# A change to a kernel

A Trainium2 kernel in raw Bass. Each change is traced through the code before it is run; then its result is given, and at the end why.

## The inputs

From the reference program:

~~~python
D_MODEL = 1024
BATCH = 1
SEQ = 256
DEPTH = 1
FOURIER_GROUPS = 4
FOURIER_GROUP_DIM = 128
D_FOURIER = FOURIER_GROUPS * FOURIER_GROUP_DIM
D_CONV = D_MODEL
CONV_WIDTH = 3
N_BRANCHES = 2
D_IN_PROJ = D_FOURIER + 3 * D_CONV + N_BRANCHES * D_MODEL
N_EXPERTS = 16
EC_CAPACITY = 2
D_EXPERT = 2048
N_MOD = 6
RMS_EPS = 1e-6
PLE_DIM = 256
HEAD_DIM = 64
DIFF_HEADS = 4
DIFF_QK = 2 * HEAD_DIM
DIFF_V = 2 * HEAD_DIM
DIFF_WIDTH = DIFF_HEADS * DIFF_V
DIL_HEADS = 8
DIL_WIDTH = DIL_HEADS * HEAD_DIM
DIL_PATTERNS = ((128, 1), (512, 4), (2048, 16))
MIX_WIDTH = DIFF_WIDTH + DIL_WIDTH
Q_BLOCK = 128
NORM_EPS = 1e-6
MASK_VALUE = -1e30
IN_SPLIT_SIZES = (
    DIFF_HEADS * DIFF_QK,
    DIFF_HEADS * DIFF_QK,
    DIFF_WIDTH,
    DIL_WIDTH,
    DIL_WIDTH,
    DIL_WIDTH,
    MIX_WIDTH,
)
IN_WIDTH = sum(IN_SPLIT_SIZES)
IN_SPLIT_IDX = tuple(int(v) for v in np.cumsum(IN_SPLIT_SIZES)[:-1])
_drawn_inputs = setup_inputs
def setup_inputs(seed=0):
    out = dict(first_inputs(seed))
    for name, value in second_inputs(seed + 1).items():
        if name != "x":
            out[name + "_2"] = value
    return out
def setup_inputs(seed=0):
    import zlib
    import numpy as np
    out = dict(_drawn_inputs(seed))
    spreads = {}
    factors = {'b_ada': 2.724,
     'g_norm_mix': 6.513,
     'b_gate': 8.0,
     'g_norm_moe': 8.0,
     'b_router': 8.0,
     'g_final': 2.761,
     'mix_norm_g_2': 4.783,
     'diff_q_norm_g_2': 8.0,
     'diff_k_norm_g_2': 8.0,
     'lambda_q1_2': 4.313,
     'lambda_k1_2': 3.138,
     'lambda_k2_2': 2.794,
     'diff_sub_norm_g_2': 8.0,
     'dil_q_norm_g_2': 8.0,
     'dil_k_norm_g_2': 8.0,
     'ple_norm_g_2': 8.0}
    for name, (base, spread) in spreads.items():
        noise = np.random.default_rng([zlib.crc32(name.encode()), seed]).standard_normal(out[name].shape)
        drawn = base * np.exp(spread * noise) if base else spread * noise
        out[name] = __import__('jax').numpy.asarray(drawn.astype(out[name].dtype))
    for name, factor in factors.items():
        out[name] = (out[name] * factor).astype(out[name].dtype)
    return out
~~~

## The kernel

This version passes the check below. Parts that the changes do not touch are left out, as marked.

~~~python
from contextlib import ExitStack
import numpy as np
import concourse.bass as bass
from concourse import mybir
F32 = mybir.dt.float32
F32R = mybir.dt.float32r
ALU = mybir.AluOpType
ACT = mybir.ActivationFunctionType
AX = mybir.AxisListType
P = 128
SEQ, D = 256, 1024
TT = SEQ // P
KD = D // P
BANK = 512
DF = 512
FG = DF // P
NE, CAP, DE = 16, 32, 2048
SLOT = 2048
RING = 16
# ... lines 20 to 24 left out
HALF = BANK // 2
FREQ = SEQ // 2 + 1
HEAD_SLOTS = ADA0 + WIN + ADA1 + ADA2 + WF + WCO + WO
EXPERT_SLOTS = 24
HEAD_PARTS, HEAD_RING = 4, RING - 4
# ... lines 30 to 33 left out
C_C, C_GMIX, C_GMOE, C_MIX2, C_PLE, C_BADA, C_BGATE, C_CONV = 0, 8, 16, 24, 32, 40, 88, 104
# ... lines 35 to 63 left out
ROWS_UNITS = ("fourier_in", "q_diff", "k_diff", "v_diff", "q_dil", "k_dil", "v_dil")
# ... lines 65 to 69 left out
IN2_CHUNK = {"q_diff": 0, "k_diff": 1, "v_diff": 2, "q_dil": 3, "k_dil": 4, "v_dil": 5, "z0": 6, "z1": 7}
WO_COLUMNS = (0, 2, 1, 3)
MIX_BANK = ((0, 2), (1, 3), (4, 5), (6, 7))
TURN_BANK = ((0, 0), (1, 1), (2, 2), (3, 0))
X_MIXED = 2 * WO
def build(nc, t, out):
    ctx = ExitStack()
    with ctx:
        def sem(name):
            return ctx.enter_context(nc.semaphore(name))
        BASE = 16512
        ring = nc.alloc_sbuf_tensor_at("ring", [P, RING, SLOT], F32, offset=BASE)
        ring_r = [nc.alloc_sbuf_tensor_at(f"ring_r{p}", [P, SLOT], F32R, offset=BASE + p * SLOT * 4) for p in range(RING)]
        psum = ctx.enter_context(nc.psum_tensor("psum", [P, 8, BANK], F32))
# ... lines 84 to 86 left out
        def own(n):
            at = top[0]
            top[0] += -(-n // 8) * 8
            return arena[:, at:at + n]
        def shaped(ap, **dims):
            names = list(dims)
            return ap.rearrange(f"p ({' '.join(names)}) -> p {' '.join(names)}", **dims)
# ... lines 94 to 96 left out
        xr = shaped(xr_flat, t=TT, d=D)
# ... lines 98 to 101 left out
        ident, slot_no = small[:, 0:P], small[:, P:P + CAP]
        ones = own(P)
        col = own(P)
        gain = own(16)
        mix_gain = own(KD)
# ... lines 107 to 114 left out
        half_sum = shaped(own(8)[:, 0:4], n=2, t=TT)
# ... lines 116 to 121 left out
        cat_at = top[0]
# ... lines 123 to 125 left out
        gfin = own(D)
# ... lines 127 to 130 left out
        def arena_at(at):
            return BASE + (RING * SLOT + at) * 4
# ... lines 133 to 135 left out
        ht_hi, ht_lo = parts("ht_hi", ht_at, KD), parts("ht_lo", stage + 7688, KD)
# ... lines 137 to 157 left out
        xt = shaped(xr_flat, k=KD, s=SEQ)
# ... lines 159 to 163 left out
        gwt = shaped(area(8712, 256), t=TT, m=P)
# ... lines 165 to 170 left out
        wr_shift = shaped(soft_flat, k=KD, e=NE)
        logit, prob, slot_of = (shaped(soft_flat[:, 32 * n:32 * n + 32], t=TT, e=NE) for n in (0, 1, 3))
# ... lines 173 to 179 stand in the diff
        pick = shaped(ht_flat[:, 0:1024], t=TT, e=NE, s=CAP)
        pick_flat = shaped(ht_flat[:, 0:1024], t=TT, n=NE * CAP)
        weigh = shaped(ht_flat[:, 1024:2048], t=TT, e=NE, s=CAP)
        weigh_flat = shaped(ht_flat[:, 1024:2048], t=TT, n=NE * CAP)
        s0_flat, wt_flat = area(0, 2048), area(2048, 2048)
        xg = shaped(s0_flat, t=TT, d=D)
# ... lines 186 to 200 left out
        def bank(b, **dims):
            return shaped(psum[:, b, :], **dims) if dims else psum[:, b, :]
# ... lines 203 to 206 left out
        dft_loaded, side_loaded, bias_loaded = (sem(n) for n in ("dft_loaded", "side_loaded", "bias_loaded"))
        router_loaded, gate_bias_loaded = sem("router_loaded"), sem("gate_bias_loaded")
        loaded = [sem(f"slot{p}_loaded") for p in range(RING)] + [sem(f"extra{p}_loaded") for p in range(2 * EXTRA)]
        slot_used = sem("slot_used")
        memset_done = sem("memset_done")
        hi_ready, lo_ready = sem("hi_ready"), sem("lo_ready")
# ... lines 213 to 218 left out
        ada_weighted, ada_added, ada_summed = sem("ada_slots_weighted"), sem("ada_slots_added"), sem("ada_partitions_summed")
        squared, mean_ready, root_ready, scale_ready, xr_ready = (sem(n) for n in ("squared", "mean_ready", "root_ready", "scale_ready", "xr_ready"))
# ... lines 221 to 227 stand in the diff
        first_ready, second_ready = sem("first_ready"), sem("second_ready")
        free = [sem(f"head_bank{b}_read") for b in range(4)]
# ... lines 230 to 238 left out
        y_ready, scattered = sem("y_ready"), sem("scattered")
# ... lines 240 to 250 left out
        def columns(w, n, first=0):
            return [rows_of(w, ((first + i) * HALF, (first + i + 1) * HALF), 0, KD) for i in range(n)]
        def row_halves(w, chunk):
            return [rows_of(w, (chunk * BANK, (chunk + 1) * BANK), FG * i, FG) for i in range(2)]
        w_ada, w_in, w_in2 = t["w_ada"][0], t["w_in"][0], t["w_in_2"][0]
        ada = [[rows_of(w_ada, (b * SLOT, (b + 1) * SLOT), k, 1) for k in range(KD)] for b in range(3)]
        head_stream = list(ada[0])
        first_slot = {f"ada0_{k}": k for k in range(KD)}
        for u, (name, _) in enumerate(HEAD_UNITS):
# ... lines 260 to 268 left out
            elif name in ("yb0", "yb1"):
                head_stream += row_halves(t["w_conv_out"][0], int(name[2]))
        first_slot["w_o"] = len(head_stream)
        head_stream += [columns(t["w_o"][0], 1, c)[0] for c in WO_COLUMNS]
        assert len(head_stream) == HEAD_SLOTS
        tail_stream = []
# ... lines 275 to 281 stand in the diff
        tail_stream += columns(t["w_ple_gate_2"][0], 4)
        def head_position(s):
# ... lines 284 to 295 left out
        def place(s):
            if s < HEAD_SLOTS:
                return head_position(s)
            if s < FIRST_TAIL:
                return expert_place(s - HEAD_SLOTS)
            return TAIL_START + (s - FIRST_TAIL) % TAIL_RING
# ... lines 302 to 313 left out
        def arrived(eng, s):
            p, n = landing[s]
            eng.wait_ge(loaded[p], 16 * n)
# ... lines 317 to 319 left out
        split_no = {s: n for n, s in enumerate(head_split + tail_split)}
        part_place = {s: HEAD_RING + n % HEAD_PARTS for n, s in enumerate(head_split)}
        part_place |= {s: tail_parts[n % TAIL_PARTS] for n, s in enumerate(tail_split)}
        part_before = {s: head_split[n - HEAD_PARTS] for n, s in enumerate(head_split) if n >= HEAD_PARTS}
# ... lines 324 to 351 left out
        def reads_before(sems, u):
            return u // 2 + (1 if sems is free else 0)
# ... lines 354 to 360 stand in the diff
        ada_adds_before = {(b, k): (KD - 1) * (b - 1) + k for b, k in ada_steps}
        ada_slot = {first_slot[f"ada{b}_{k}"]: (b, k) for b, k in ada_steps}
# ... lines 363 to 384 left out
        def _(sp):
# ... lines 386 to 395 left out
            def load_expert(i, e, slots):
# ... lines 397 to 402 left out
                at = expert_place(e)
# ... lines 404 to 439 left out
            for c in range(3):
                sp.wait_ge(out_ready, TT * (c + 1))
                cols = slice(c * HALF, (c + 1) * HALF)
                sp.dma_start(out[0, :, cols].rearrange("(t p) d -> p t d", p=P), x[:, :, cols]).then_inc(stored, 16)
            for tt in range(TT):
                sp.wait_ge(out_ready, TT * 3 + tt + 1)
                sp.dma_start(out[0, tt * P:(tt + 1) * P, 3 * HALF:], x[:, tt, 3 * HALF:]).then_inc(stored, 16)
            sp.wait_ge(stored, 16 * 5)
        @block.gpsimd
        def _(pool):
# ... lines 450 to 452 left out
            for row, name in enumerate(("diff_q_norm_g_2", "diff_k_norm_g_2", "dil_q_norm_g_2", "dil_k_norm_g_2")):
                for half in range(2):
                    pool.dma_start(vec2[row:row + 1, half * DH:(half + 1) * DH], t[name]).then_inc(gain_loaded, 16)
# ... lines 456 to 464 left out
                pool.dma_start(lam_in[:, n, :], t[name][0].partition_broadcast(P)).then_inc(lam_loaded, 16)
# ... lines 466 to 472 stand in the diff
            def take_weigh(e, h):
# ... lines 474 to 480 left out
            pool.wait_ge(slot_used, HEAD_SLOTS + RING + 2 * EXTRA)
            pool.dma_start(w_pp, rows_of(t["w_ple_proj_2"][0], (0, D), 0, 2)).then_inc(pp_loaded, 16)
            pool.dma_start(gfin, t["g_final"].partition_broadcast(P)).then_inc(side_loaded, 16)
# ... lines 484 to 491 left out
            pool.wait_ge(slot_used, first_slot["q_diff"] + 1)
            pool.dma_start(bias, t["bias"].rearrange("(t p) h s -> p t h s", p=P)).then_inc(bias_loaded, 16)
        @block.tensor
        def _(pe):
            mm = nc.tensor.matmul
            def end_first(ins):
                ins.then_inc(first_ready, 1)
            def end_second(ins, slots):
                if slots:
                    ins.then_inc(slot_used, slots)
                else:
                    ins.then_inc(second_ready, 1)
            def split_product(to, left, right, start, stop):
                mm(to, left[0], right[0], start=start, stop=False)
                mm(to, left[0], right[1], start=False, stop=False)
                return mm(to, left[1], right[0], start=False, stop=stop)
# ... lines 508 to 513 stand in the diff
            def transposed_product(s, u, act_parts):
                for j in range(2):
                    w = split_slot(s + j, k=KD, n=HALF)
                    for c in range(2):
                        for k in range(KD):
                            last = split_product(bank(2 * (u % 2) + j, c=2, s=SEQ)[:, c, :], [h[:, k, c * P:(c + 1) * P] for h in w],
                                                 [a[:, k, :] for a in act_parts], k == 0, k == KD - 1)
                    last.then_inc(slot_used, 1)
            def half_products(s, u, act_parts, others=0):
                for i in range(2):
                    w = split_slot(s + i, k=FG, n=BANK)
                    for j in range(2):
                        for c in range(2):
                            at = slice((2 * j + c) * P, (2 * j + c + 1) * P)
# ... lines 528 to 533 left out
                    last.then_inc(slot_used, 1 if i else 1 + others)
            def first_product(s, u, await_k):
                for i in range(2):
                    w = split_slot(s + i, k=FG, n=BANK)
                    for tt in range(TT):
                        for kk in range(FG):
                            k = FG * i + kk
                            if tt == 0:
                                await_k(k)
# ... lines 543 to 546 left out
                    last.then_inc(slot_used, 1)
            def columns_rows(s, to, act_parts, await_k=None, before_last=None):
                w = split_slot(s, k=KD, n=HALF)
                for tt in range(TT):
                    for k in range(KD):
                        if await_k and tt == 0:
                            await_k(k)
                        last = split_product(to(tt), [a[:, k, tt * P:(tt + 1) * P] for a in act_parts], [h[:, k, :] for h in w],
                                             k == 0, k == KD - 1)
# ... lines 556 to 565 stand in the diff
                        pe.wait_ge(sems[2 * (u % 2) + j], reads_before(sems, u))
            def turn_norm(n, banks):
# ... lines 568 to 575 stand in the diff
                            cols = slice((2 * q + c) * P, (2 * q + c + 1) * P)
                            last = nc.tensor.transpose(to, (x if n else xr)[:, tt, cols], ident)
                    last.then_inc(norm_turned, 1)
# ... lines 579 to 584 left out
            def modulation(k, to):
# ... lines 586 to 590 left out
                last.then_inc(slot_used, 1)
# ... lines 592 to 620 left out
            for u, (name, slots) in enumerate(HEAD_UNITS):
# ... lines 622 to 643 left out
                elif name == "group":
                    await_read(pe, free, head_u["seq23"])
                    for j in range(2):
                        for c in range(2):
                            to, g = bank(2 * (u % 2) + j, c=2, s=SEQ)[:, c, :], 2 * j + c
                            for mirrored, cols in ((False, slice(0, FREQ)), (True, slice(FREQ, SEQ))):
                                for part in range(2):
                                    half = ab[:, g, part * FREQ:(part + 1) * FREQ]
# ... lines 652 to 655 left out
                elif name in ("ya0", "ya1"):
                    await_read(pe, free, head_u["group"])
                    w = split_slot(first_slot[name], k=FG, n=BANK)
                    for j in range(2):
                        for c in range(2):
                            at = slice((2 * j + c) * P, (2 * j + c + 1) * P)
# ... lines 662 to 722 left out
            mm(psum[:, 7, 0:NE], ones, shift_sum, start=True, stop=True).then_inc(base_done, 1)
            mix_product(2, 0, range(KD))
            mix_product(2, 1, range(KD))
            pe.wait_ge(x_ready, 4)
# ... lines 727 to 729 left out
            pe.wait_ge(x_ready, 6)
# ... lines 731 to 733 left out
            pe.wait_ge(x_ready, 7)
# ... lines 735 to 738 left out
            pe.wait_ge(x_ready, 8)
# ... lines 740 to 743 left out
            for tt in range(TT):
                last = mm(psum[:, 5, tt * NE:(tt + 1) * NE], logit_rows[:, tt * P:(tt + 1) * P], stack, start=True, stop=True)
            last.then_inc(logits_done, 1)
            pe.wait_ge(prob_ready, 1)
# ... lines 748 to 756 stand in the diff
            last.then_inc(mask_turned, 1)
            def gather(h):
                for tt in range(TT):
                    for g in range(4):
                        cols = x[:, tt, g // 2 * BANK:(g // 2 + 1) * BANK].rearrange("q (p j) -> q p j", j=4)[:, :, g % 2 * 2:g % 2 * 2 + 2]
                        last = mm(psum[32 * g:32 * g + 32, 2, 0:HALF].rearrange("s (p j) -> s p j", j=2), pick_cur[h][:, tt, :], cols,
# ... lines 763 to 791 left out
            def expert(i, h, looped=False, side=False):
                def weights(j, **dims):
                    e = h * EXPERT_SLOTS + j + 2 * EXPERT_SLOTS * (1 if looped else i)
                    at = expert_place(e)
# ... lines 796 to 799 left out
                def hidden_product(b):
                    for k in range(KD):
# ... lines 802 to 808 left out
                        last.then_inc(slot_used, 1)
# ... lines 810 to 824 left out
                for j in range(8):
                    w = weights(16 + j, k=2, n=D)
                    for n in range(2):
                        for kk in range(2):
                            f = 2 * j + kk
                            q = f % 4
                            last = mm(psum[32 * q:32 * q + 32, 2 + n, :], act_t[:, f % 4, (f // 4) * CAP:(f // 4 + 1) * CAP],
                                      w[:, kk, n * BANK:(n + 1) * BANK], start=(f < 4), stop=(f >= 12), tile_position=(0, 32 * q))
                    last.then_inc(slot_used, 1)
                    if side:
# ... lines 835 to 843 stand in the diff
                expert(0, h, side=h == 1)
            with pe.Fori(1, NE // 2 - 1) as i:
                for h in range(2):
# ... lines 847 to 853 stand in the diff
                await_read(pe, tfree, tail_u["turn_k_" + kind])
                if a:
# ... lines 856 to 864 left out
            def out_product(i):
# ... lines 866 to 875 left out
                last.then_inc(slot_used, 1)
            for u, (name, slots) in enumerate(TAIL_UNITS):
                begin(tfree, u)
                if name == "scale_row":
                    pe.wait_ge(xr_ready, 4)
                    for tt in range(TT):
                        last = mm(psum[:, 2 * (u % 2) + tt, 0:P], ones, diag_r[:, tt, :], start=True, stop=True)
                        end_first(last) if tt == 0 else end_second(last, 0)
# ... lines 884 to 890 stand in the diff
                    for j in range(2):
                        for c in range(2):
                            for tt in range(TT):
                                last = nc.tensor.transpose(bank(2 * (u % 2) + j, c=2, t=TT, m=P)[:, c, tt, :],
                                                           qn[i][:, tt, (2 * j + c) * P:(2 * j + c + 1) * P], ident)
                        end_first(last) if j == 0 else end_second(last, 0)
# ... lines 897 to 933 left out
                else:
# ... lines 935 to 940 left out
                    for j in range(2):
# ... lines 942 to 945 left out
                        end_first(last) if j == 0 else end_second(last, 0)
# ... lines 947 to 949 left out
            for i in range(4):
                out_product(i)
# ... lines 952 to 958 stand in the diff
                             lambda ins: ins.then_inc(gate_half, 1))
        @block.scalar
        def _(act):
# ... lines 962 to 970 left out
            for at, src in other_vectors:
                act.dma_start(vec1[at:at + src.shape[0], :], src).then_inc(vec_loaded, 16)
# ... lines 973 to 976 left out
            def squares(n, wait, rows=x, unused=xr):
                for tt in range(TT):
                    wait(tt)
                    f(unused[:, tt, :], rows[:, tt, :], ACT.Square, accum_out=stat[:, n, 0, tt:tt + 1]).then_inc(squared, 1)
            def load_root():
                f(spare_root, ones[:, 0:1], ACT.Sqrt)
            def load_exp():
                f(spare_root, ones[:, 0:1], ACT.Exp)
            def half_squares(n, tt):
                cols = slice(n * BANK, (n + 1) * BANK)
                f(xr[:, tt, cols], x[:, tt, cols], ACT.Square, accum_out=half_sum[:, n, tt:tt + 1]).then_inc(squared, 1)
# ... lines 988 to 990 left out
            def split_ahead(slots):
                for s in slots:
                    arrived(act, s)
# ... lines 994 to 1006 stand in the diff
            roots(0)
            def weigh_ada(b, k):
                s = first_slot[f"ada{b}_{k}"]
                arrived(act, s)
                w = ring[:, place(s), :]
                f(w, w, ACT.Copy, scale=c_act[:, k:k + 1]).then_inc(ada_weighted, 1)
            def modulation_rows(b, from_bank):
                if b:
                    act.wait_ge(ada_summed, b)
                else:
                    act.wait_ge(slot_used, first_slot[f"ada0_{KD - 1}"] + 1)
                f(mod_rows[b], bank(from_bank), ACT.Copy).then_inc(mod_rows_ready, 1)
            modulation_rows(0, 4)
            s = first_slot["fourier_in"]
            first, half = ring[:, place(s), :], SLOT // 2
            arrived(act, s)
            f(ring_r[part_place[s]][:, 0:half], first[:, 0:half], ACT.Copy).then_inc(first_hi, 1)
            act.wait_ge(mod_ready, 1)
            for q in range(4):
                act.wait_ge(norm_spread, q + 1)
                f(ht_hi[:, 2 * q:2 * q + 2, :], norm_tmp[:, 2 * q:2 * q + 2, :], ACT.Copy).then_inc(norm_hi, 1)
                if q == 0:
                    f(ring_r[part_place[s]][:, half:], first[:, half:], ACT.Copy).then_inc(hi_ready, 1)
            split_ahead([first_slot["fourier_in"] + 1])
            for u, (name, _) in enumerate(HEAD_UNITS):
# ... lines 1032 to 1061 left out
                elif name[:2] in ("ga", "gb"):
# ... lines 1063 to 1066 left out
                    for j in range(2):
                        await_bank(act, "head", u, j)
                        for c in range(2):
                            k = 4 * int(name[2]) + 2 * j + c
                            at = C_BGATE + (0 if name[:2] == "ga" else KD) + k
# ... lines 1072 to 1076 left out
            def quarter_squares(i):
                for tt in range(TT):
                    cols = slice(WO_COLUMNS[i] * HALF, (WO_COLUMNS[i] + 1) * HALF)
# ... lines 1080 to 1120 left out
            def split(name, i=0):
                split_ahead([first_slot[name] + i])
# ... lines 1123 to 1131 left out
            def unit(name):
# ... lines 1133 to 1152 left out
                elif name in ("v_diff", "v_dil"):
                    at = 512 * (name == "v_dil")
                    await_bank(act, "tail", u, 0)
                    f(v[:, 0, at:at + 512], bank(b), ACT.Copy, scale=stat[:, 3, 3, 0:1]).then_inc(tfree[b], 1)
                elif name == "scale_row":
                    await_bank(act, "tail", u, 0)
                    f(scale_row[:, 0:P], bank(b)[:, 0:P], ACT.Copy).then_inc(tfree[b], 1)
# ... lines 1160 to 1167 left out
                elif name.startswith(("turn_w", "turn_e")):
                    i = {"turn_w0": 0, "turn_w1": 8, "turn_e0a": 0, "turn_e0b": 8, "turn_e1a": 0, "turn_e1b": 8}[name]
                    await_bank(act, "tail", u, 0)
                    f(wt[:, i:i + 4, :], bank(b, i=4, m=P), ACT.Copy).then_inc(tfree[b], 1)
                elif name == "pv_diff":
                    act.wait_ge(qk_mean, 4)
                    for tt in range(TT):
                        await_bank(act, "tail", u, tt)
                        f(sqt[:, tt, :], bank(b + tt), ACT.Square).then_inc(qk_squared, 1)
                        f(cat[:, tt, 0:512], bank(b + tt), ACT.Copy).then_inc(tfree[b + tt], 1)
                elif name.startswith("turn_cat"):
                    act.wait_ge(slot_used, first_slot["z1"] + 2)
                    for j in range(2):
# ... lines 1181 to 1194 stand in the diff
            unit("q_diff")
            split("q_dil", 1)
            head_root(0)
            unit("k_diff")
# ... lines 1199 to 1238 left out
            unit("turn_cat1")
            split("w_out", 3)
# ... lines 1241 to 1247 stand in the diff
                    half_squares(n, tt)
            roots(4)
            act.wait_ge(scale_ready, 5)
            split("w_gate", 3)
            for c in range(4):
                for tt in range(TT):
                    if tt:
                        act.wait_ge(slot_used, first_slot["w_gate"] + c + 1)
                    else:
                        act.wait_ge(gate_half, c + 1)
                    f(gt[:, tt, c * HALF:(c + 1) * HALF], bank(gate_bank(c, tt))[:, 0:HALF], ACT.Sigmoid,
                      scale=stat[:, 4, 3, tt:tt + 1]).then_inc(gate_sig, 1)
        @block.vector
        def _(dve):
            count = [0]
            V = nc.vector
            def link(ins):
# ... lines 1265 to 1271 stand in the diff
                    link(V.tensor_tensor(stat[:, n, 0, :], half_sum[:, 0, :], half_sum[:, 1, :], ALU.add))
                if quarters:
                    link(V.tensor_reduce(stat[:, n, 0, :], quarter_sum.rearrange("p i t -> p t i"), AX.X, ALU.add))
                V.tensor_scalar(stat[:, n, 1, :], stat[:, n, 0, :], 1.0 / D, EPS, ALU.mult, ALU.add).then_inc(mean_ready, 1)
# ... lines 1276 to 1279 left out
            def norm_rows(n, halves=False):
                mean_rows(n, halves)
                root_rows(n)
            def norm_diagonal(n):
                for tt in range(TT):
                    V.tensor_scalar(diag_r[:, tt, :], ident, stat[:, n, 3, tt:tt + 1], None, ALU.mult).then_inc(xr_ready, 1)
            def split_ahead(slots):
                for s in slots:
                    dve.wait_ge(hi_ready, split_no[s] + 1)
                    V.tensor_tensor(ring_r[place(s)][:], ring[:, place(s), :], ring_r[part_place[s]][:].bitcast(F32),
# ... lines 1290 to 1303 stand in the diff
                at = slice(16 * b, 16 * b + 16)
                link(V.tensor_tensor(shaped(mod_t[:, at], g=4, c=4), src, shaped(col[:, C_BADA + 16 * b:C_BADA + 16 * b + 16], g=4, c=4), ALU.add))
# ... lines 1306 to 1309 left out
            V.tensor_copy(col, psum[:, 7, P:2 * P]).then_inc(vec_ready, 1)
# ... lines 1311 to 1320 left out
            for tt in range(TT):
                V.tensor_scalar(xr[:, tt, :], x[:, tt, :], stat[:, 0, 3, tt:tt + 1], None, ALU.mult).then_inc(xr_ready, 1)
# ... lines 1323 to 1350 left out
            first, first_r, half = ring[:, place(s), :], ring_r[part_place[s]], SLOT // 2
# ... lines 1352 to 1364 left out
            for u, (name, _) in enumerate(HEAD_UNITS):
# ... lines 1366 to 1383 left out
                elif name in ("c0", "c1"):
# ... lines 1385 to 1391 left out
                    for tap in range(3):
                        for c in range(4):
# ... lines 1394 to 1397 left out
                            else:
                                ins = V.scalar_tensor_tensor(conv[:, c, :], src, col[:, w:w + 1], conv[:, c, :], ALU.mult, ALU.add)
# ... lines 1400 to 1447 left out
            for g, row in ((0, gm_row), (1, gf_row)):
                for n in range(2):
                    dve.wait_ge(gate_row_done, 2 * g + n + 1)
                    cols = slice(n * BANK, (n + 1) * BANK)
# ... lines 1452 to 1461 left out
            def mix_quarter(i, tt):
                c = WO_COLUMNS[i]
                cols = slice(c * HALF, (c + 1) * HALF)
# ... lines 1465 to 1493 left out
            for tt in range(TT):
                ins = V.scalar_tensor_tensor(logit[:, tt, :], psum[:, 5, tt * NE:(tt + 1) * NE], stat[:, 1, 3, tt:tt + 1], base, ALU.mult, ALU.add)
# ... lines 1496 to 1548 left out
            def split(name, i=0):
                split_ahead([first_slot[name] + i])
# ... lines 1551 to 1584 left out
            def diff_weights(a):
# ... lines 1586 to 1592 left out
                for hh in range(4):
                    ins = V.scalar_tensor_tensor(s[:, 2 * hh, :], s[:, 2 * hh + 1, :], soft[:, a, 3, 2 * hh + 1:2 * hh + 2], s[:, 2 * hh, :],
# ... lines 1595 to 1607 left out
            def cat_gate(i):
                u = tail_u[f"turn_cat{i}"]
                dve.wait_ge(z_gated, 2 * i + 2)
                for j in range(2):
                    await_bank(dve, "tail", u, j)
                    b, k = 2 * (u % 2) + j, 4 * i + 2 * j
                    if i == 0:
                        ins = V.scalar_tensor_tensor(szt[:, k:k + 2, :], bank(b, c=2, s=SEQ), sub_gain, szt[:, k:k + 2, :], ALU.mult, ALU.mult)
                    else:
                        ins = V.tensor_tensor(szt[:, k:k + 2, :], bank(b, c=2, s=SEQ), szt[:, k:k + 2, :], ALU.mult)
# ... lines 1618 to 1630 left out
            def unit(name):
# ... lines 1632 to 1640 left out
                elif name in ("v_diff", "v_dil"):
                    at = 512 * (name == "v_dil")
# ... lines 1643 to 1658 left out
                                    bank(b + j)[:, 0:256].rearrange("p (h e) -> p h e", h=4), r, ALU.mult).then_inc(tfree[b + j], 1)
            def add_half(n):
# ... lines 1661 to 1679 stand in the diff
            link(V.tensor_tensor(stat[:, 3, 0, :], stat[:, 3, 0, :], first, ALU.mult))
            norm_rows(3)
# ... lines 1682 to 1750 left out
            split("w_gate", 0)
            dve.wait_ge(out_half, 1)
# ... lines 1753 to 1759 stand in the diff
            split("w_gate", 3)
            for c in range(4):
                cols = slice(c * HALF, (c + 1) * HALF)
                for tt in range(TT):
                    dve.wait_ge(gate_sig, 2 * c + tt + 1)
                    link(V.tensor_tensor(gt[:, tt, cols], gt[:, tt, cols], pp[:, tt, cols], ALU.mult))
                    V.tensor_tensor(x[:, tt, cols], x[:, tt, cols], gt[:, tt, cols], ALU.add).then_inc(out_ready, 1)
def vec_sources(t):
    found = [(C_C, t["c"].rearrange("b (k p) -> (b k) p", p=P))]
    for at, name in ((C_GMIX, "g_norm_mix"), (C_GMOE, "g_norm_moe"), (C_MIX2, "mix_norm_g_2"), (C_PLE, "ple_norm_g_2"),
                     (C_BADA, "b_ada"), (C_BGATE, "b_gate")):
# ... lines 1771 to 1791 left out
~~~

## The check

Each version is built for the chip and then run in the instruction-level simulator with its race detector on. The run must end, and the outputs must be finite and agree with the reference within bounds. A version can fail by a data race, a semaphore race, a deadlock, NaN or inf, wrong values, a read of memory that it has not written, or a refusal by the build. The simulator fills memory that was never written with NaN and refuses most reads of bytes that still belong to an earlier tile.

## Change 1, to the kernel above

~~~diff
--- before.py
+++ after.py
@@ -173,7 +173,6 @@
         route = shaped(head_flat[:, 0:8], c=4, t=TT)
         top8, shift_sum, stack = head_flat[:, 8:16], head_flat[:, 32:48], head_flat[:, 48:64]
         quarter_sum = shaped(head_flat[:, 16:24], i=WO, t=TT)
-        zero = nc.alloc_sbuf_tensor_at("zero", [P, BANK], mybir.dt.bfloat16, offset=arena_at(cat_at))[:]
         logit_rows = gm_row[:, 256:512]
         left_t, order_t = gm_row[:, 256:512], squares_out[0]
         p_rows = shaped(gm_row[:, 512:1024], t=TT, c=SEQ)
@@ -221,7 +220,9 @@
         norm_turned = sem("norm_turned")
         norm_spread, norm_hi, norm_lo = sem("norm_spread"), sem("norm_hi"), sem("norm_lo")
         fm_hi_ready, st_hi_ready, st_ready, z_hi_ready, z_ready = (sem(n) for n in ("fm_hi_ready", "st_hi_ready", "st_ready", "z_hi_ready", "z_ready"))
-        x_ready, zero_ready = sem("x_ready"), sem("zero_ready")
+        x_ready = sem("x_ready")
+        entry_hi, entry_lo = sem("entry_half_hi"), sem("entry_half_lo")
+        stream_kept, rows_back = sem("stream_kept"), sem("rows_back")
         shift_ready, base_done, base_ready = sem("shift_ready"), sem("base_done"), sem("base_ready")
         mix_done, x_turned, xt_act, xt_dve = (sem(n) for n in ("mix_done", "x_turned", "xt_act", "xt_dve"))
         slot_ready, taken = sem("slot_ready"), sem("taken")
@@ -275,7 +276,7 @@
         for name, _ in TAIL_UNITS:
             if name in IN2_CHUNK:
                 first_slot[name] = FIRST_TAIL + len(tail_stream)
-                tail_stream += columns(w_in2, 2, 2 * IN2_CHUNK[name])
+                tail_stream += row_halves(w_in2, IN2_CHUNK[name]) if name in ROWS_UNITS else columns(w_in2, 2, 2 * IN2_CHUNK[name])
         first_slot["w_out"] = FIRST_TAIL + len(tail_stream)
         tail_stream += [rows_of(t["w_out_2"][0], (0, D), 2 * i, 2) for i in range(4)]
         first_slot["w_gate"] = FIRST_TAIL + len(tail_stream)
@@ -354,7 +355,7 @@
         def await_read(eng, sems, u):
             for j in range(2):
                 eng.wait_ge(sems[2 * (u % 2) + j], reads_before(sems, u) + 1)
-        SCATTER_BANKS = [4 + 2 * tt + n for n in range(2) for tt in range(TT)]
+        STREAM_BANKS = range(4, 8)
         def gate_bank(c, tt):
             return (4 + c if c < 2 else c - 2) + 2 * tt
         ada_steps = [bk for u in sorted(ADA_BEFORE) for bk in ADA_BEFORE[u]]
@@ -466,7 +467,6 @@
             for row, q in ((gm_row, Q_GATE_M), (gf_row, Q_GATE_F)):
                 pool.dma_start(row, t["b_ada"][0, q * P:q * P + D].partition_broadcast(P)).then_inc(gate_bias_loaded, 16)
             pool.wait_ge(x_ready, X_MIXED)
-            nc.gpsimd.memset(zero, 0.0).then_inc(zero_ready, 1)
             pool.dma_start(p_rows, t["p_2"][0, 0].rearrange("(t p) c -> p t c", p=P)).then_inc(p_loaded, 16)
             def take_pick(e, h):
                 nc.gpsimd.tensor_copy(pick_cur[h], pick_flat[:, :, bass.ds(e * CAP, CAP)]).then_inc(taken, 1)
@@ -508,6 +508,8 @@
             def split_slot(s, **dims):
                 if s == first_slot["fourier_in"]:
                     pe.wait_ge(first_lo, 1)
+                elif s == first_slot["q_diff"]:
+                    pe.wait_ge(entry_lo, 1)
                 else:
                     pe.wait_ge(lo_ready, len([n for n in split_no if n <= s]))
                 return [shaped(ring_r[p][:], **dims) for p in (part_place[s], place(s))]
@@ -556,10 +558,22 @@
                     if before_last and tt == 0:
                         before_last(last)
                 last.then_inc(slot_used, 1)
-            def rows_product(s, u, await_k=None):
+            def rows_product(s, u, await_pair=None):
                 for i in range(2):
-                    columns_rows(s + i, lambda tt: bank(2 * (u % 2) + tt)[:, i * HALF:(i + 1) * HALF], (ht_hi, ht_lo),
-                                 await_k if i == 0 else None, end_first if i else None)
+                    w = split_slot(s + i, k=FG, n=BANK)
+                    for pair in range(2) if await_pair else (None,):
+                        if await_pair:
+                            await_pair(2 * i + pair)
+                        for tt in range(TT):
+                            for kk in (2 * pair, 2 * pair + 1) if await_pair else range(FG):
+                                k = FG * i + kk
+                                last = split_product(bank(2 * (u % 2) + tt), [a[:, k, tt * P:(tt + 1) * P] for a in (ht_hi, ht_lo)],
+                                                     [h[:, kk, :] for h in w], k == 0, k == KD - 1)
+                            if k == KD - 1 and tt == 0:
+                                end_first(last)
+                        if await_pair and i and pair == 0:
+                            turn_stream_back()
+                    last.then_inc(slot_used, 1)
             def begin(sems, u):
                 for j in range(2):
                     if reads_before(sems, u):
@@ -568,8 +582,8 @@
                 if n == 0:
                     pe.wait_ge(xr_ready, 2)
                 for q in range(4):
-                    if n >= 3 and q % 2 == 0:
-                        pe.wait_ge(x_ready, X_MIXED + (2 if n == 3 else 8) + q)
+                    if n and q % 2 == 0:
+                        pe.wait_ge(x_ready, X_MIXED + 6 + q)
                     for c in range(2):
                         for tt in range(TT):
                             to = bank(banks[q], c=2, t=TT, m=P)[:, c, tt, :]
@@ -748,9 +762,9 @@
             for tt in range(TT):
                 last = nc.tensor.transpose(psum[0:NE, 1, tt * P:(tt + 1) * P], prob[:, tt, :], ident)
             last.then_inc(prob_turned, 1)
-            pe.wait_ge(zero_ready, 1)
-            for b in range(4):
-                mm(bank(4 + b), zero[:, 0:P], zero, start=True, stop=True)
+            for k in range(KD):
+                for tt in range(TT):
+                    nc.tensor.transpose(bank(4 + k // 2, c=2, t=TT, m=P)[:, k % 2, tt, :], x[:, tt, k * P:(k + 1) * P], ident)
             pe.wait_ge(mask_ready, 1)
             for tt in range(TT):
                 last = nc.tensor.transpose(psum[:, 0, tt * NE:(tt + 1) * NE], order_t[0:NE, tt * P:(tt + 1) * P], ident[0:NE, 0:NE])
@@ -835,9 +849,12 @@
                         side_step(j)
                 for n in range(2):
                     pe.wait_ge(y_ready, 4 * i + (2 * h + n + 1))
-                    for tt in range(TT):
-                        last = mm(bank(4 + 2 * tt + n), gwt[:, tt, :], y[:, n, :], start=False, stop=True, skip_group_check=True)
-                    last.then_inc(scattered, 1)
+                    for q in (2 * n, 2 * n + 1):
+                        for c in range(2):
+                            at = (2 * q + c) * P - n * BANK
+                            last = mm(bank(4 + q, c=2, s=SEQ)[:, c, :], y[:, n, at:at + P], gwt.rearrange("p t m -> p (t m)"),
+                                      start=False, stop=True, skip_group_check=True)
+                        last.then_inc(scattered, 1)
                 if side:
                     pe.wait_ge(pp_kept, 4)
             for h in range(2):
@@ -847,7 +864,18 @@
                     expert(i, h, looped=True)
             for h in range(2):
                 expert(NE // 2 - 1, h)
-            turn_norm(3, SCATTER_BANKS)
+            def await_entry(pair):
+                pe.wait_ge(norm_lo, pair + 1)
+                if pair == 1:
+                    pe.wait_ge(lo_ready, split_no[first_slot["q_diff"]] + 1)
+            def turn_stream_back():
+                pe.wait_ge(norm_lo, 4)
+                pe.wait_ge(stream_kept, 4)
+                for n in range(2):
+                    for tt in range(TT):
+                        for c in range(4):
+                            last = nc.tensor.transpose(bank(4 + 2 * tt + n, c=4, m=P)[:, c, :], xt[:, 4 * n + c, tt * P:(tt + 1) * P], ident)
+                        last.then_inc(rows_back, 1)
             def score_product(a):
                 kind = ("diff", "dil")[a // 2]
                 await_read(pe, tfree, tail_u["turn_q_" + kind])
@@ -884,7 +912,7 @@
                 elif name in ("z0", "z1"):
                     transposed_product(first_slot[name], u, (ht_hi, ht_lo))
                 elif name in IN2_CHUNK:
-                    rows_product(first_slot[name], u, (lambda k: pe.wait_ge(norm_lo, k // 2 + 1)) if u == 0 else None)
+                    rows_product(first_slot[name], u, await_entry if u == 0 else None)
                 elif name.startswith(("turn_q", "turn_k")):
                     i = ("turn_q_diff", "turn_k_diff", "turn_q_dil", "turn_k_dil").index(name)
                     pe.wait_ge(qn_ready, 2 * i + 2)
@@ -952,7 +980,7 @@
             await_read(pe, tfree, len(TAIL_UNITS) - 2)
             await_read(pe, tfree, len(TAIL_UNITS) - 1)
             turn_norm(4, range(4))
-            pe.wait_ge(x_ready, X_MIXED + 10)
+            pe.wait_ge(x_ready, X_MIXED + 8)
             for c in range(4):
                 columns_rows(first_slot["w_gate"] + c, lambda tt: bank(gate_bank(c, tt))[:, 0:HALF], (ht_hi, ht_lo),
                              (lambda k: pe.wait_ge(norm_lo, 4 + k // 2 + 1)) if c == 0 else None,
@@ -994,13 +1022,20 @@
                     if s in part_before:
                         act.wait_ge(slot_used, part_before[s] + 1)
                     f(ring_r[part_place[s]][:], ring[:, place(s), :], ACT.Copy).then_inc(hi_ready, 1)
-            def split_norm(n, banks, scale):
-                for q in range(4):
-                    act.wait_ge(norm_turned, 4 * n + q + 1)
-                    for c in range(2):
-                        k = 2 * q + c
-                        ins = f(ht_hi[:, k, :], bank(banks[q], c=2, s=SEQ)[:, c, :], ACT.Copy, scale=scale[:, k:k + 1])
-                    ins.then_inc(norm_hi, 1)
+            def split_pair(q, b, scale):
+                for k in (2 * q, 2 * q + 1):
+                    ins = f(ht_hi[:, k, :], bank(b, c=2, s=SEQ)[:, k % 2, :], ACT.Copy, scale=scale[:, k:k + 1])
+                ins.then_inc(norm_hi, 1)
+            def split_stream(q):
+                act.wait_ge(scattered, 4 * (NE - 1) + q + 1)
+                split_pair(q, STREAM_BANKS[q], mix_gain)
+            def split_entry(half):
+                s = first_slot["q_diff"]
+                cols = slice(half * SLOT // 2, (half + 1) * SLOT // 2)
+                if half == 0:
+                    arrived(act, s)
+                    act.wait_ge(slot_used, part_before[s] + 1)
+                f(ring_r[part_place[s]][:, cols], ring[:, place(s), cols], ACT.Copy).then_inc(hi_ready if half else entry_hi, 1)
             act.wait_ge(c_turned, 1)
             f(sig_c, psum[:, 7, 0:KD], ACT.Sigmoid).then_inc(sig_c_ready, 1)
             squares(0, lambda tt: act.wait_ge(x_loaded, 16))
@@ -1181,14 +1216,24 @@
                         k = 4 * int(name[-1]) + 2 * j
                         act.wait_ge(tfree[b + j], reads_before(tfree, u) + 1)
                         f(ht_hi[:, k:k + 2, :], szt[:, k:k + 2, :], ACT.Copy).then_inc(yt_hi_ready, 1)
-            split("q_diff", 0)
+            load_root()
+            split_entry(0)
+            split_stream(0)
+            split_entry(1)
+            split_stream(1)
+            split_stream(2)
             split("q_diff", 1)
-            load_root()
-            split_norm(1, SCATTER_BANKS, mix_gain)
+            split_stream(3)
+            for q in range(4):
+                f(xt[:, 2 * q:2 * q + 2, :], bank(STREAM_BANKS[q], c=2, s=SEQ), ACT.Copy).then_inc(stream_kept, 1)
             split("k_diff", 0)
-            squares(2, lambda tt: act.wait_ge(x_ready, X_MIXED + 4))
+            for n in range(2):
+                for tt in range(TT):
+                    act.wait_ge(rows_back, 2 * n + tt + 1)
+                    at = (2 * n + tt) * BANK
+                    f(wt_flat[:, at:at + BANK], bank(4 + 2 * tt + n), ACT.Square, accum_out=half_sum[:, n, tt:tt + 1]).then_inc(squared, 1)
             split("k_diff", 1)
-            squares(3, lambda tt: act.wait_ge(x_ready, X_MIXED + 4 + tt + 1), xg, shaped(wt_flat, t=TT, d=D))
+            squares(3, lambda tt: act.wait_ge(x_ready, X_MIXED + 2 + tt + 1), xg, xr)
             roots(2)
             roots(3)
             split("q_dil", 0)
@@ -1241,7 +1286,9 @@
             split("w_gate", 0)
             split("w_gate", 1)
             load_root()
-            split_norm(2, range(4), col[:, C_PLE:C_PLE + KD])
+            for q in range(4):
+                act.wait_ge(norm_turned, 4 + q + 1)
+                split_pair(q, q, col[:, C_PLE:C_PLE + KD])
             split("w_gate", 2)
             for n in range(2):
                 for tt in range(TT):
@@ -1265,7 +1312,7 @@
                 count[0] += 1
                 ins.then_inc(dve_chain, 1)
                 dve.wait_ge(dve_chain, count[0])
-            sums_before = [0, 2, 2 + X_MIXED, 4 + X_MIXED, 6 + X_MIXED]
+            sums_before = [0, 2, 2 + X_MIXED, 6 + X_MIXED, 8 + X_MIXED]
             def mean_rows(n, halves=False, quarters=False):
                 dve.wait_ge(squared, sums_before[n] + (4 if halves else X_MIXED if quarters else 2))
                 if halves:
@@ -1290,14 +1337,23 @@
                                     ALU.subtract).then_inc(lo_ready, 1)
             def rest(to, whole, hi, ready):
                 V.tensor_tensor(to, whole, hi.bitcast(F32), ALU.subtract).then_inc(ready, 1)
-            def split_norm(banks, scale, at):
-                for q in range(4):
-                    dve.wait_ge(norm_hi, at + q + 1)
-                    for c in range(2):
-                        k = 2 * q + c
-                        ins = V.scalar_tensor_tensor(ht_lo[:, k, :], bank(banks[q], c=2, s=SEQ)[:, c, :], scale[:, k:k + 1],
-                                                     ht_hi[:, k, :].bitcast(F32), ALU.mult, ALU.subtract)
-                    ins.then_inc(norm_lo, 1)
+            def split_pair(q, b, scale, at):
+                dve.wait_ge(norm_hi, at + q + 1)
+                for k in (2 * q, 2 * q + 1):
+                    ins = V.scalar_tensor_tensor(ht_lo[:, k, :], bank(b, c=2, s=SEQ)[:, k % 2, :], scale[:, k:k + 1],
+                                                 ht_hi[:, k, :].bitcast(F32), ALU.mult, ALU.subtract)
+                ins.then_inc(norm_lo, 1)
+            def split_stream(q):
+                split_pair(q, STREAM_BANKS[q], mix_gain, 4)
+            def split_entry(half):
+                s = first_slot["q_diff"]
+                cols = slice(half * SLOT // 2, (half + 1) * SLOT // 2)
+                if half:
+                    dve.wait_ge(hi_ready, split_no[s] + 1)
+                else:
+                    dve.wait_ge(entry_hi, 1)
+                V.tensor_tensor(ring_r[place(s)][:, cols], ring[:, place(s), cols], ring_r[part_place[s]][:, cols].bitcast(F32),
+                                ALU.subtract).then_inc(lo_ready if half else entry_lo, 1)
             def modulation_columns(b, from_bank):
                 dve.wait_ge(mod_turned, b + 1)
                 src = bank(from_bank, c=4, g=4, r=32)[:, :, :, 0].rearrange("p c g -> p g c")
@@ -1661,19 +1717,22 @@
                 cols = slice(n * BANK, (n + 1) * BANK)
                 for tt in range(TT):
                     V.tensor_tensor(x[:, tt, cols], x[:, tt, cols], bank(4 + 2 * tt + n), ALU.add).then_inc(x_ready, 1)
-            split("q_diff", 0)
+            split_entry(0)
+            split_stream(0)
+            split_entry(1)
+            split_stream(1)
+            split_stream(2)
+            split("q_diff", 1)
+            split_stream(3)
+            split("k_diff", 0)
+            dve.wait_ge(side_loaded, 16)
             for n in range(2):
-                dve.wait_ge(scattered, 2 * NE - 1 + n)
-                add_half(n)
-            split_norm(SCATTER_BANKS, mix_gain, 4)
-            split("q_diff", 1)
-            split("k_diff", 0)
-            dve.wait_ge(x_ready, X_MIXED + 4)
-            dve.wait_ge(side_loaded, 16)
-            for tt in range(TT):
-                V.tensor_tensor(xg[:, tt, :], x[:, tt, :], gfin, ALU.mult).then_inc(x_ready, 1)
+                cols = slice(n * BANK, (n + 1) * BANK)
+                for tt in range(TT):
+                    dve.wait_ge(rows_back, 2 * n + tt + 1)
+                    V.tensor_tensor(xg[:, tt, cols], bank(4 + 2 * tt + n), gfin[:, cols], ALU.mult).then_inc(x_ready, 1)
             split("k_diff", 1)
-            norm_rows(2)
+            norm_rows(2, halves=True)
             dve.wait_ge(squared, sums_before[3] + 2)
             first = stat[:, 2, 3, :]
             link(V.tensor_tensor(stat[:, 3, 0, :], stat[:, 3, 0, :], first, ALU.mult))
@@ -1753,7 +1812,8 @@
             add_half(0)
             dve.wait_ge(slot_used, first_slot["w_out"] + 4)
             add_half(1)
-            split_norm(range(4), col[:, C_PLE:C_PLE + KD], 8)
+            for q in range(4):
+                split_pair(q, q, col[:, C_PLE:C_PLE + KD], 8)
             split("w_gate", 1)
             split("w_gate", 2)
             norm_rows(4, halves=True)
~~~

### Trace

1. Hunks in order.
- `zero` is dropped.
- `zero_ready` is dropped; `entry_hi`, `entry_lo`, `stream_kept` and `rows_back` are added.
- Row units in the tail stream now load with `row_halves`.
- `STREAM_BANKS` is banks 4..7.
- The pool memset goes.
- `split_slot` has a special case for `q_diff`.
- `rows_product` runs by pairs of k for `q_diff`.
- `turn_norm` wait numbers change.
- The zero matmuls become 16 transposes of `x` into banks 4..7.
- The scatter is transposed, with 4 `scattered` increments per expert.
- `await_entry` and `turn_stream_back` are added, and `rows_product` for `q_diff` uses them.
- The gate wait becomes `X_MIXED + 8`.
- ACT gets `split_pair`, `split_stream` and `split_entry`, a tail copying banks 4..7 into `xt`, and squares straight from the banks.
- `sums_before` changes.
- DVE gets the matching splits, and `xg` is read from PSUM.

2. Counters. The `x_ready` base is `X_MIXED` = 8. The four `xg` writes give 12, `add_half(0)` gives 14 and `add_half(1)` gives 16. `turn_norm(4)` waits 8+6+0 = 14 and 8+6+2 = 16, and the gate waits 16. `squares(3)` waits 11 and 12. The DVE order is (n0,t0), (n0,t1), (n1,t0), (n1,t1), so row block 0 is whole at 11 and block 1 at 12. `squared`: norm 2 now adds 4, so norm 3 starts at 2+8+4, which has to equal `sums_before[3]` = 6+8. It does, and norm 4 starts at 8+8. The numbers agree.

3. `scattered`. Sixteen experts at 4 each give 64. `split_stream(q)` waits 60+q+1, that is 61..64. Expert 15 increments in q order 0,1,2,3, so bank 4+q has its last product before ACT reads it.

4. Does `q_diff` hang? ACT gives `entry_hi`, DVE gives `entry_lo`, and PE starts on the half kk = 0,1. At pair 1 PE waits `lo_ready` for the whole slot, raised by `split_entry(1)`. For i=1, pair 0 it needs `norm_lo` 3, then `turn_stream_back` waits `norm_lo` 4 and `stream_kept` 4. ACT reaches `stream_kept` after `split("q_diff", 1)` and `split_stream(3)`, and neither needs this PE product in the printed lines. `part_before[s]` is indexed directly for a tail slot; the entries are built in left-out lines. No cycle shows.

5. `row_halves` with `split_slot(s + i, k=FG, n=BANK)`: 4*512 = 2048 = `SLOT`. Slot i holds k 4i..4i+3. Output is `bank(2*(u%2)+tt)`, [128, 512], one bank. start is at k=0 and stop at k=7, with one group per bank, so pairing is sound. `end_first` comes at tt=0, k=7.

6. Are the seed bits right? The old code wrote each whole bank with one start=True matmul, setting all 512 column bits. The new code does four transposes of 128 columns in a bank: (k even,t0), (k even,t1), (k odd,t0), (k odd,t1). The Trainium skill's PSUM page says a start clears the written-bits of the whole 2 KiB bank on the quadrants touched, and calls four packed transposes fine only because nothing accumulates. Here the first scatter product has `start=False`. If `transpose` carries the start flag, only columns 384..511 keep set bits, and columns 0..383 are overwritten by expert 0's product, losing `x` there. The flag `nc.tensor.transpose` gives is not printed, so this is likely wrong values, unproved.

7. Could bits already be set from earlier? Bank 5 last took `psum[:, 5, ...]` logits, 32 columns with start=True. That leaves most columns clear unless the transposes set them. Step 6 therefore depends wholly on the transposes.

8. Buffers freed early. Formerly the splits began after every scatter product; now `ht_lo` pair 2 is written after `scattered` 63. `ht_lo` stands at `stage + 7688`, so k=4 starts at `stage + 8712`. `gwt` is `area(8712, 256)`. If `area` counts from `stage` (its definition is left out), `ht_lo[:, 4, :]` is exactly `gwt`. PE's q=3 products still read `gwt` and only raise 64. DVE's write in `split_stream(2)` waits `norm_hi` 7, which rests on 63. In that case nothing orders the two.

9. ACT and DVE on one bank. In the old split loop ACT read bank q, raised `norm_hi`, then moved to another bank. Now, after `split_stream(3)`, ACT reads bank 4 again for `stream_kept`, with no wait on `norm_lo`. DVE may still be in its bank 6 or 7 split. On the last trip ACT reads bank 7 while DVE's `split_stream(3)` reads bank 7; no semaphore separates them.

10. The row banks are plainer. PE raises `rows_back` to 1 after bank 4 (n=0, tt=0). ACT: `act.wait_ge(rows_back, 2 * n + tt + 1)`, then Square of `bank(4 + 2 * tt + n)`. DVE: `dve.wait_ge(rows_back, 2 * n + tt + 1)`, then multiply of the same bank by `gfin`. Both waits are met by the same increment. The middle trip (n=0, tt=1) puts both on bank 6 at 2; the last (n=1, tt=1) puts both on bank 7 at 4. The skill counts a ScalarE read with a VectorE read on one bank and quadrant as a collision, with wrong data for the readers. Does another wait separate them? DVE has `split("k_diff", 0)` first, which needs ACT's copy of it, and ACT performs that copy immediately before its squares. That leaves ACT and DVE free together. Nothing orders the pair.

11. `xt` reuse. ACT's `squares(3)` writes `xr`, the same bytes as `xt`, but ACT has waited `rows_back` 4, after PE's last read of `xt`. This closes. ACT's `wt_flat` scratch spans 4*512 = 2048, within its area.

12. Weighing. The unordered bank accesses of steps 9 and 10 stand on printed lines, and step 8 adds a likely unordered write over `gwt`. The lost seed of step 6 would show only in the final comparison, after the race detector has spoken. The forecast is an access conflict first, with wrong values the alternative if the detector passes over read pairs and the `gwt` overlap is not real.

Verdict before the run: it fails with a data race (chance of passing: 17 in 100).

### Result

The version failed with a data race.

~~~text
PsumBankConflict: PSUM bank conflict (core 0): Activation READ(psum) and the earlier DVE READ(psum) both use PSUM bank 4, partitions 0-31, and nothing orders them: the earlier instruction is DVE instruction #322 and engine Activation is only synchronized with DVE instructions through #319.
Prior Instruction I-5352 : DVE TensorScalarPtr out=[dt.float32r@ht_lo_68_set+256:[[2048, 128], [1, 256]]] in=[dt.float32@psum_set+2304:[[4096, 128], [1, 256]], dt.float32@arena_66_set+6577:[[20400, 128], [1, 1]], dt.float32@ht_hi_67_set+256:[[2048, 128], [1, 256]]] op0=AluOpType.mult reverse0=False op1=AluOpType.subtract reverse1=False apply_transpose=False is_tensor_scalar_addr=False is_scalar_tensor_tensor=True is_tensor_tensor_scan=False negate_second_output=False  update:S[norm_lo]++1
Current Instruction I-4608 : ACT Activation out=[dt.float32@arena_66_set+2048:[[20400, 128], [1, 512]]] in=[dt.float32@psum_set+2048:[[4096, 128], [1, 512]], 0, 1, 0] func=ActivationFunctionType.Copy  update:S[stream_kept]++1
~~~

## Trying a fix

Step 9 found it: ACT's `stream_kept` copy of bank 4 (#4608) lacks an order after DVE #322, the k=1 `norm_lo` split. Each copy needs `norm_lo` q+1. Step 10's rows need the same cure. Step 8's likely overlap and step 6's lost seed bits are closed too.

~~~diff
--- before.py
+++ after.py
@@ -765,5 +765,6 @@
             for k in range(KD):
                 for tt in range(TT):
-                    nc.tensor.transpose(bank(4 + k // 2, c=2, t=TT, m=P)[:, k % 2, tt, :], x[:, tt, k * P:(k + 1) * P], ident)
+                    mm(bank(4 + k // 2, c=2, t=TT, m=P)[:, k % 2, tt, :], x[:, tt, k * P:(k + 1) * P], ident,
+                       start=(k % 2 == 0 and tt == 0), stop=True, skip_group_check=True)
             pe.wait_ge(mask_ready, 1)
             for tt in range(TT):
@@ -1226,4 +1227,5 @@
             split_stream(3)
             for q in range(4):
+                act.wait_ge(norm_lo, q + 1)
                 f(xt[:, 2 * q:2 * q + 2, :], bank(STREAM_BANKS[q], c=2, s=SEQ), ACT.Copy).then_inc(stream_kept, 1)
             split("k_diff", 0)
@@ -1231,4 +1233,5 @@
                 for tt in range(TT):
                     act.wait_ge(rows_back, 2 * n + tt + 1)
+                    act.wait_ge(x_ready, X_MIXED + 2 * n + tt + 1)
                     at = (2 * n + tt) * BANK
                     f(wt_flat[:, at:at + BANK], bank(4 + 2 * tt + n), ACT.Square, accum_out=half_sum[:, n, tt:tt + 1]).then_inc(squared, 1)
@@ -1345,4 +1348,5 @@
                 ins.then_inc(norm_lo, 1)
             def split_stream(q):
+                dve.wait_ge(scattered, 4 * NE)
                 split_pair(q, STREAM_BANKS[q], mix_gain, 4)
             def split_entry(half):
~~~

ACT now reads banks 4 to 7 only after DVE's split, and the row banks only after DVE's `xg` write. DVE raises both counts before needing a later ACT result, so no cycle shows. The wait for 64 `scattered` keeps `ht_lo` off `gwt`. Identity products with one start per bank leave all columns marked. An overlap of `ht_hi` with `y`, or another left-out reuse, remains the risk. Chance of passing: 72 in 100.

The patched version passed the check.

The run confirms that the patched version passes; it was not run on a chip. The ordering added to the copies and squares cures the bank fault. The wait for 64 `scattered` rested on the left-out `area`, the seed rewrite on an unprinted flag, and neither was tested alone. That wait guards all four pairs, though step 8 needs only `split_stream(2)`; pairs 0 and 1 lose their overlap with the last scatter. In the forecast, "only after DVE's split" holds for the copies: ACT's own `split_stream` reads come first.

## Why change 1 failed

The deciding rule is the checker's: two engines on one bank and quadrant need an order, even read against read. The PSUM page of the Trainium skill states the same for the chip. Before the change ACT had no second read of the split's data in these banks in the printed lines: its squares read `x` after `x_ready`.

On a chip an overlap would raise `PSUM_COLLISION` and corrupt reads. For the reported bank 4 pair it needs DVE to lag by several operations, so harm is possible on some schedules (not run).

The trace in hindsight. Step 9 decided it. The result settles step 9 alone. Step 10's unordered pair stands in the printed code; the patched version removes it by making ACT wait for DVE's `xg` write. Step 8 rested on the unseen `area`, so its overlap is likely, not shown. Step 6 rested on an unprinted transpose flag; the patched version starts each bank once with `mm`. Lost seed bits are likely if each transpose carries the start flag, but no run compared the values of the unpatched change. Step 4's `part_before` entries were also unprinted.

To carry over. When a change adds an access to a PSUM bank, or lets two engines reach it after the same increment, check that waits order every pair of accesses by different engines to the same bank and quadrant, read against read included. A forward handoff such as `norm_hi` does not order the first engine's later access after the second engine's.
